# A change to a kernel

A Trainium2 kernel in raw Bass. Each change is traced through the code before it is run; then its result is given, and at the end why.

## The inputs

From the reference program:

~~~python
D_MODEL = 2048
BATCH = 1
SEQ = 256
DEPTH = 2
N_HEADS = 32
HEAD_DIM = 64
SWA_KV_HEADS = 4
SWA_WINDOW = 128
Q_BLOCK = 128
NSA_KV_HEADS = 4
CMP_LEN = 32
CMP_STRIDE = 16
CMP_HIDDEN = 512
SEL_LEN = 64
SEL_TOPK = 16
NSA_WINDOW = 512
D_FF = 5632
CONV_WIDTH = 3
RMS_EPS = 1e-6
MASK_VALUE = -1e30
FORCE_VALUE = 1e30
N_MIXERS = 2
N_SWA_LAYERS = (DEPTH + 1) // 2
N_NSA_LAYERS = DEPTH // 2
SWA_IN = N_HEADS * HEAD_DIM + 2 * SWA_KV_HEADS * HEAD_DIM
NSA_IN = N_HEADS * HEAD_DIM + 6 * NSA_KV_HEADS * HEAD_DIM + 3 * N_HEADS
F32 = jnp.float32
kernel_name = 'hybrid_swa_sink_nsa_convffn'
_drawn_inputs = setup_inputs
def setup_inputs(seed: int = 0) -> dict:
    key = jax.random.key(seed)
    ks = iter(jax.random.split(key, 32))
    def rnd(shape, scale):
        return jax.random.normal(next(ks), shape, jnp.float32) * scale
    HD = N_HEADS * HEAD_DIM
    return {
        'x': rnd((BATCH, SEQ, D_MODEL), 1.0),
        'norm_g': 1.0 + rnd((DEPTH, 4, D_MODEL), 0.02),
        'swa_w_in': rnd((N_SWA_LAYERS, D_MODEL, SWA_IN), D_MODEL ** -0.5),
        'swa_b_in': rnd((N_SWA_LAYERS, SWA_IN), 0.02),
        'swa_sinks': rnd((N_SWA_LAYERS, N_HEADS), 0.5),
        'swa_w_o': rnd((N_SWA_LAYERS, HD, D_MODEL), HD ** -0.5),
        'swa_b_o': rnd((N_SWA_LAYERS, D_MODEL), 0.02),
        'nsa_w_in': rnd((N_NSA_LAYERS, D_MODEL, NSA_IN), D_MODEL ** -0.5),
        'nsa_cmp_pe': rnd((N_NSA_LAYERS, 2, CMP_LEN, HEAD_DIM), 0.1),
        'nsa_cmp_w1': rnd((N_NSA_LAYERS, 2, CMP_LEN * HEAD_DIM, CMP_HIDDEN), (CMP_LEN * HEAD_DIM) ** -0.5),
        'nsa_cmp_b1': rnd((N_NSA_LAYERS, 2, CMP_HIDDEN), 0.02),
        'nsa_cmp_w2': rnd((N_NSA_LAYERS, 2, CMP_HIDDEN, HEAD_DIM), CMP_HIDDEN ** -0.5),
        'nsa_cmp_b2': rnd((N_NSA_LAYERS, 2, HEAD_DIM), 0.02),
        'nsa_w_o': rnd((N_NSA_LAYERS, HD, D_MODEL), HD ** -0.5),
        'ffn_w_gate': rnd((DEPTH, D_MODEL, D_FF), D_MODEL ** -0.5),
        'ffn_w_up': rnd((DEPTH, D_MODEL, D_FF), D_MODEL ** -0.5),
        'ffn_conv_w': rnd((DEPTH, CONV_WIDTH, D_FF), CONV_WIDTH ** -0.5),
        'ffn_conv_b': rnd((DEPTH, D_FF), 0.02),
        'ffn_w_down': rnd((DEPTH, D_FF, D_MODEL), D_FF ** -0.5),
    }
def setup_inputs(seed=0):
    import zlib
    import numpy as np
    out = dict(_drawn_inputs(seed))
    spreads = {}
    factors = {'nsa_cmp_b1': 6.862, 'nsa_cmp_b2': 4.131, 'ffn_conv_b': 3.557}
    for name, (base, spread) in spreads.items():
        noise = np.random.default_rng([zlib.crc32(name.encode()), seed]).standard_normal(out[name].shape)
        drawn = base * np.exp(spread * noise) if base else spread * noise
        out[name] = jnp.asarray(drawn.astype(out[name].dtype))
    for name, factor in factors.items():
        out[name] = (out[name] * factor).astype(out[name].dtype)
    return out
~~~

## The kernel

This version passes the check below. Parts that the changes do not touch are left out, as marked.

~~~python
from contextlib import ExitStack
import numpy as np
import concourse.bass as bass
from concourse import mybir
F32 = mybir.dt.float32
F32R = mybir.dt.float32r
ALU = mybir.AluOpType
ACT = mybir.ActivationFunctionType
P = 128
S = 256
D = 2048
F = 5632
# ... lines 13 to 16 left out
KT = D // P
FT = F // P
UNIT = 512
UT = UNIT // P
NF = F // UNIT
CK = 2
CW = CK * UNIT
RING = 4
CH = KT // CK
CHF = FT // CK
FC = CK * P
# ... lines 28 to 34 left out
TT = S // P
NP = 16
KV0, Q0, O0, FF0, DN0 = 0, 1, 5, 9, 31
KC1, KS1, KW1, WK1, WV1, Q1, O1, FF1, DN1 = 35, 36, 37, 38, 39, 40, 44, 48, 70
# ... lines 39 to 43 left out
TURNED_SUMS = 2
X_BANKS = 3
BLOCKS = 16
LAG = 2
FIRST_SLOT = 3
# ... lines 49 to 58 stand in the diff
CHUNKS = first_chunk(UNITS)
MIXED_AT = first_chunk(KS1)
def used_up(u, c=CH - 1):
    return MIXED_AT + MIXED.index((u, c)) + 1
# ... lines 63 to 66 left out
def halves_before(u):
    without = [b for base in (O0, DN0, O1, DN1) for b in range(base, base + 4)]
# ... lines 69 to 127 left out
def build_program(nc, x, gains, stream, b_in, b_o, sinks, conv, pe, b1, w2, b2k, b2v, w_gates, out):
    with ExitStack() as ctx:
        def sb(name, shape, dt=F32, c=ctx):
            return c.enter_context(nc.sbuf_tensor(name, [P] + shape if isinstance(shape, list) else shape, dt))
        def sem(name):
            return ctx.enter_context(nc.semaphore(name))
        sets = [ctx.enter_context(nc.psum_tensor(f"set{i}", [P, UT, 512], F32)) for i in range(2)]
# ... lines 135 to 137 left out
        norm_banks = [sets[0], sets[1], sets[0], sets[1], sets[1]]
# ... lines 139 to 174 left out
        with ExitStack() as c:
            bo_rows = sb("bo_rows", [D], F32, c)
            gain_rows = sb("gain_rows", [D], F32, c)
# ... lines 178 to 187 left out
        with ExitStack() as c:
            out_f = sb("out_f", [KT, S], F32, c)
        with ExitStack() as c:
# ... lines 191 to 228 left out
            with ExitStack() as c2:
                wg_raw = sb("wg_raw", [KT, 96], F32, c2)
# ... lines 231 to 254 left out
        half_ready, evacuated = sem("half_ready"), sem("evacuated")
        const_in, late_in, filled = sem("const_in"), sem("late_in"), sem("filled")
        gains_in, rows_in, bo_in = sem("gains_in"), sem("rows_in"), sem("bo_in")
        x_in = [sem(f"x_in{c}") for c in range(CH)]
        post_in = sem("post_in")
        rows_turned = sem("rows_turned")
        q_scaled = sem("q_scaled")
# ... lines 262 to 267 stand in the diff
        r_spread, rnorm_ready = sem("r_spread"), sem("rnorm_ready")
        y_first, y_scaled = sem("y_first"), sem("y_scaled")
        y_part_sum, y_part_ready, y_root, y_inverse = sem("y_part_sum"), sem("y_part_ready"), sem("y_root"), sem("y_inverse")
        k_dup_ready, v_turned, v_ready = sem("k_dup_ready"), sem("v_turned"), sem("v_ready")
# ... lines 272 to 293 left out
        out_ready, out_done = sem("out_ready"), sem("out_done")
        diag_part = sem("diag_part")
# ... lines 296 to 300 left out
        def turn_bank(c, kt, t):
            return 2 if c == 0 and kt == 1 else t if c == 0 else c % 2
        def turned_half(n):
            return [norm_banks[n][:, t, t * P:(t + 1) * P] for t in range(TT)]
        def h_before(n):
            return CH * n
# ... lines 307 to 339 left out
        def before_in_set(u):
            for v in range(u - 1, -1, -1):
                if set_of(v) == set_of(u):
                    return v
            return None
        block = ctx.enter_context(nc.Block())
        @block.sync
        def _(sp):
# ... lines 348 to 353 left out
            def x_chunk(c):
                sp.dma_start(xT[:, c * CK:(c + 1) * CK], x[:, c * CK:(c + 1) * CK]).then_inc(x_in[c], 16)
            x_chunk(0)
            for j in range(CK):
                sp.dma_start(raw[:, 0, j * UNIT:(j + 1) * UNIT],
                             stream[0][:, j * UNIT:(j + 1) * UNIT]).then_inc((raw_first, raw_in[0])[j], 16)
            for s in range(1, RING):
                x_chunk(s)
                sp.dma_start(raw[:, s, :], stream[s]).then_inc(raw_in[s], 16)
            for s in range(RING):
                x_chunk(RING + s)
            sp.dma_start(post_sb[:, 0:4], gains.rearrange("p (n two) k -> p n two k", two=2)[:, :, 1]).then_inc(post_in, 16)
            sp.dma_start(post_sb[:, 4], b_o).then_inc(post_in, 16)
            for s in range(RING):
                sp.wait_ge(lo_ready, s + 1)
                sp.dma_start(raw[:, s, :], stream[RING + s]).then_inc(raw_in[s], 16)
            for dst, src in consts:
                sp.dma_start(dst, src).then_inc(const_in, 16)
            turns = stream.rearrange("(n s) p c -> n s p c", s=RING)
            def fetch_run(lo, hi):
                with sp.Fori(0, (hi - lo) // RING) as n:
                    for s in range(RING):
                        sp.wait_ge(lo_ready, n * RING + (lo - RING + s + 1))
                        sp.dma_start(raw[:, s, :], turns[n + lo // RING, s]).then_inc(raw_in[s], 16)
            def fetch_outputs(o):
                for n, (k, c) in enumerate(PAIR_ORDER):
                    g = first_chunk(o) + n
                    sp.wait_ge(lo_ready, g - RING + 1)
                    sp.dma_start(raw[:, g % RING, :], stream[first_chunk(o + k) + c]).then_inc(raw_in[g % RING], 16)
# ... lines 383 to 385 left out
            for n, (u, c) in enumerate(MIXED):
                g = MIXED_AT + n
                sp.wait_ge(lo_ready, g - RING + 1)
                sp.dma_start(raw[:, g % RING, :], stream[first_chunk(u) + c]).then_inc(raw_in[g % RING], 16)
            fetch_run(MIXED_AT + len(MIXED), first_chunk(O1))
            fetch_outputs(O1)
            fetch_run(first_chunk(O1 + 2), CHUNKS)
# ... lines 393 to 399 stand in the diff
            nc.gpsimd.memset(eps[:], EPS).then_inc(filled, 1)
            nc.gpsimd.memset(ident[:], 0.0).then_inc(filled, 1)
            pool.wait_ge(filled, 3)
            nc.gpsimd.affine_select(out=ident[:], in_=ident[:], compare_op=ALU.not_equal, fill=1.0, base=0,
# ... lines 404 to 422 left out
            def bias_tables(layer):
# ... lines 424 to 427 left out
                for i in range(HPG):
                    slope = float(np.exp2(np.float32(-8.0 * (i + 1) / NH)))
                    step(nc.gpsimd.tensor_scalar(bias[:, i, :], dist[:], slope, 1.0, ALU.mult, ALU.mult))
# ... lines 431 to 464 left out
            for layer in range(2):
                if layer == 1:
                    pool.wait_ge(chunk_used, first_chunk(KC1))
# ... lines 468 to 476 left out
                def normalize(m):
# ... lines 478 to 483 left out
                    pool.sem_inc(passed_pool, 1)
                    ends = (0, P, CAUSAL)
                    for h, s in enumerate(pair_heads(layer, m)):
                        i, kind = attention_items(layer)[s]
                        if kind == "swa":
# ... lines 489 to 492 left out
                            nc.gpsimd.tensor_scalar(e[:, P:S], e[:, P:S], recip[:, n, h, 1:2], 1.0, ALU.mult,
                                                    ALU.mult).then_inc(probs_ready, 1)
# ... lines 495 to 507 left out
                def next_bias(m):
# ... lines 509 to 511 left out
                    for h, s in enumerate(pair_heads(layer, m)):
# ... lines 513 to 516 left out
                        pool.sem_inc(passed_pool, 1)
                        t = bias_c[:].rearrange("p a b n -> p (a b n)") if kind == "cmp" else bias[:, i, :]
                        nc.gpsimd.tensor_scalar(t, t, 0.25, 1.0, ALU.mult, ALU.mult).then_inc(bias_ready, 1)
# ... lines 520 to 536 left out
        def _(pe):
            mm = nc.tensor.matmul
            def chunk(c, last_c, g, slot, u, rhs, width, kt0, at, tile_before=None, spread=0, low_ready=0):
                w = width
                for j in range(CK):
# ... lines 542 to 549 left out
                    if first and low_ready:
                        pe.wait_ge(lo_ready, g + 1)
                        for t in range(UT):
                            if t >= CK and set_of(u) == 0:
                                pe.wait_ge(evacuated, UT * (u - 1) + CK * (t - 1))
                            elif at is not None:
                                pe.wait_ge(evacuated, at + t)
# ... lines 557 to 559 left out
                        for t in range(UT):
                            mm(sets[set_of(u)][:, t, w:2 * w], whi[:, slot, t * P:(t + 1) * P], r[:, w:2 * w], start=False,
                               stop=False)
                        continue
                    if u == KV0 and j == 0 and c < last_c:
# ... lines 565 to 572 left out
                        if c == 0:
                            pe.wait_ge(h_ready, 1)
                            pe.wait_ge(lo_ready, 1)
                        continue
                    for t in range(UT + 1):
                        if t < UT:
                            if tile_before and t % CK == 0:
                                tile_before(c * UT + j * CK + t // CK)
                            if c == 0 and j == 0 and at is not None:
                                pe.wait_ge(evacuated, at + t)
# ... lines 583 to 592 left out
                            if t < UT:
                                high(t)
                            if t > 0:
                                last = low(t - 1)
# ... lines 597 to 603 stand in the diff
                    g0 = first_chunk(u) + c
                    if waits:
                        waits(c)
                    chunk(c, n - 1, more_g + g0, g0 % RING, u, lambda kt: source[:, kt, :], width, CK * c, at,
# ... lines 608 to 610 left out
            def token_chunk(u, k, source, c, g, tile_before=None):
# ... lines 612 to 616 left out
                for m, (j, t, i) in enumerate(turns):
                    kt = CK * c + j
                    cols = slice(j * UNIT, (j + 1) * UNIT)
                    if tile_before and m % 3 == 0:
                        tile_before(m // 3)
                    if kt == 0 and i == 0:
                        pe.wait_ge(evacuated, UT * (u if u == O1 else u - 1))
                    if m == 0:
                        pe.wait_ge(lo_ready, g + 1)
                    part = slice(S * (i == 2) + t * P, S * (i == 2) + (t + 1) * P)
                    w = wlo if i == 1 else whi
                    final = kt == CK * n - 1 and i == 2
                    ins = mm(sets[0][:, CK * (k % 2) + t, :], source[:, kt, part], w[:, g % RING, cols],
# ... lines 630 to 644 left out
                                (lambda tile, n=n: before(n * UT + tile)) if n * UT <= LAST_SLOT else None)
            def turn_x(n, c):
                if n == 0:
                    pe.wait_ge(x_in[c], 16)
# ... lines 649 to 655 stand in the diff
                if n == 4 and c >= UT:
                    pe.wait_ge(out_ready, c - UT + 1)
                for kt in range(CK):
                    for t in range(TT):
                        if c == 0 and 1 <= n < 4:
                            if kt == 0 and t == 1:
                                ins.then_inc(x_half_turned, 1)
                                keep_busy(1)
                                pe.wait_ge(x_half, TT * n)
                            if kt == 1 and t == 0:
                                ins.then_inc(x_half_turned, 1)
                                pe.wait_ge(x_ready, CH * (n - 1) + 1)
                        if n == 0:
# ... lines 669 to 675 stand in the diff
            def h_waits(n):
                def waits(c):
                    if n > 0 and c == 0:
                        pe.wait_ge(h_hi_half, n)
# ... lines 680 to 684 left out
                    elif c + 1 < CH:
                        turn_x(n, c + 1)
                    pe.wait_ge(h_ready, h_before(n) + c + 1)
                return waits
# ... lines 689 to 696 stand in the diff
                    mm(sets[1][:, UT - 1, 0:P], ones[:], ident[:], start=True, stop=True)
            def warm_up():
                for _ in range(FIRST_PRODUCTS):
                    mm(sets[1][:, UT - 1, 0:P], ones[:], ones[:], start=True, stop=True)
            def spread_r(n):
                if n == 0:
                    pe.wait_ge(post_in, 32)
                    nc.tensor.transpose(norm_banks[0][0:5 * KT, UT - 1, S:S + P], post_sb[:].rearrange("p a b -> p (a b)"),
                                        ident[:])
                pe.wait_ge(diag_ready, n + 1)
                mm(norm_banks[n][:, UT - 1, 0:S], ones[:], diag[:].rearrange("p a b -> p (a b)"), start=True,
                   stop=True).then_inc(r_spread, 1)
            def q_chunk(u, c, g, banks, tile_before=None):
                slot = g % RING
                for j in range(CK):
                    kt = CK * c + j
                    r = hs[:, kt, :]
                    if kt == KT - 1 or kt == 0 and u > Q1:
# ... lines 715 to 717 left out
                    for n, (t, i) in enumerate(turns):
                        if tile_before and n % 6 == 0:
                            tile_before(c * UT + j * CK + n // 6)
                        if kt == 0 and n == 0:
                            if u in (Q0 + 1, KW1):
                                pe.wait_ge(rnorm_ready, 1 if u < KW1 else 3)
                            if u in (Q0 + 2, Q0 + 3):
                                pe.wait_ge(evacuated, UT * (u - 1))
                            if u in (Q1, Q1 + 1):
                                pe.wait_ge(evacuated, UT * ((KW1 if u == Q1 else KS1) + 1))
                        if kt == 0 and n in (0, 6) and u in (Q1 + 2, Q1 + 3):
                            pe.wait_ge(evacuated, UT * (u - 1) + (2 if n == 0 else 4))
                        if j == 0 and n == 0:
                            pe.wait_ge(lo_ready, g + 1)
                        cols = slice(j * UNIT + t * P, j * UNIT + (t + 1) * P)
# ... lines 733 to 745 left out
            def attention(layer, host):
# ... lines 747 to 752 left out
                def scores(m, n):
# ... lines 754 to 761 left out
                    if kind == "cmp":
                        for p in range(HPG // 2):
                            pe.wait_ge(evacuated, UT * (q0 + g) + p + 1)
# ... lines 765 to 768 left out
                    if kind == "swa":
                        pe.wait_ge(evacuated, UT * (q0 + g) + i // 2 + 1)
# ... lines 771 to 869 left out
            def compress_chunk(u, c, g):
                n = u - WK1
                if c == 0:
                    pe.wait_ge(block_ready, n + 1)
                    pe.wait_ge(pads_ready, n + 1)
                    pe.wait_ge(evacuated, UT * (KC1 + 1))
# ... lines 876 to 890 left out
            def gate_products(c):
                o = sets[1][0:96, 1, :]
                if c == 0:
                    pe.wait_ge(wg_ready, 1)
                    pe.wait_ge(evacuated, UT * (KC1 + 1))
# ... lines 896 to 955 left out
            for layer in range(2):
# ... lines 957 to 964 left out
                else:
                    turn_x(n, 0)
                    unit(KC1, hs, waits=h_waits(n), tile_before=mid_chunk(n), low_ready=n)
# ... lines 968 to 998 left out
            def tail_tiles(c):
                for kt in range(CK):
                    for t in range(TT):
                        yield (t, slice(kt * P, (kt + 1) * P), sets[1][:, c, kt * S + t * P:kt * S + (t + 1) * P])
# ... lines 1003 to 1016 stand in the diff
        def _(act):
            A = nc.scalar.activation
            def split(g0, more=0, turn=0):
                slot = g0 % RING
# ... lines 1021 to 1023 left out
                A(whi[:, slot, :], raw[:, slot, :], ACT.Copy).then_inc(hi_ready, 1)
            def loop_terms(lp):
                return (lp[0] * lp[1], lp[0] * (lp[1] // RING * 16), lp[0] * lp[2]) if lp else (0, 0, 0)
            def unit_first_half(u, lp=None, bias_of=None, scale=1.0, width=S, by_tile=False):
# ... lines 1028 to 1030 left out
                if bias_of is None:
                    if scale == 1.0 and not by_tile:
                        A(half[:, st, :, 0:width], sets[st][:, :, 0:width], ACT.Copy).then_inc(half_ready, UT)
                    else:
                        for t in range(UT):
                            A(half[:, st, t, :], sets[st][:, t, 0:S], ACT.Copy, scale=scale).then_inc(half_ready, 1)
                else:
                    for t in range(UT):
                        A(half[:, st, t, :], sets[st][:, t, 0:S], ACT.Identity, bias=bias_of(t),
                          scale=scale).then_inc(half_ready, 1)
            def unit(u, evac, lp=None, done=RING, after_split=None, norm_next=False):
                more, turn, _ = loop_terms(lp)
                n = CHF if (DN0 <= u < DN0 + 4 or u >= DN1) else CH
# ... lines 1044 to 1052 left out
            def load_sqrt():
                A(spare[:], eps[:], ACT.Sqrt)
            def take_root(k):
                act.wait_ge(total_sq, k + 1)
                A(root[:], sq_total[:], ACT.Sqrt, bias=eps[:], scale=1.0 / D).then_inc(root_ready, 1)
            def square_x(n, q):
                if n > 0:
                    act.wait_ge(x_ready, CH * (n - 1) + CK * (q + 1))
                else:
                    act.wait_ge(x_copied, CK * (q + 1))
                for t in range(TT):
                    if q > 0:
                        act.wait_ge(x_squared, 8 * n + 2 * (q - 1) + t + 1)
                    elif n > 0:
# ... lines 1067 to 1072 stand in the diff
                for kt in range(CK):
                    if c == 0 and kt == 0:
# ... lines 1075 to 1080 stand in the diff
                    ins = A(hs[:, c * CK + kt, 0:S], norm_banks[n][:, turn_bank(c, kt, 0), kt * S:(kt + 1) * S], ACT.Copy,
                            scale=g_sb[:, gain, c * CK + kt:c * CK + kt + 1])
                ins.then_inc(h_hi_ready, 1)
            def high_of_x(c):
                act.wait_ge(x_in[c], 16)
                for kt in range(CK):
                    k = c * CK + kt
                    ins = A(hs[:, k, 0:S], xT[:, k, :], ACT.Copy, scale=g_sb[:, 0, k:k + 1])
# ... lines 1089 to 1091 left out
            def bias_kv(which):
                act.wait_ge(summed, which + 1)
                t = (k_raw, v_raw)[which]
                for f in range(2):
                    b = 16 + 2 * which + f
                    A(t[:, 0, f, :], t[:, 0, f, :], ACT.Identity, bias=b_in_sb[:, b:b + 1]).then_inc(kv_biased, 1)
            def split_first():
                for j in range(CK):
                    act.wait_ge((raw_first, raw_in[0])[j], 16)
                    A(whi[:, 0, j * UNIT:(j + 1) * UNIT], raw[:, 0, j * UNIT:(j + 1) * UNIT],
                      ACT.Copy).then_inc((hi_first, hi_ready)[j], 1)
# ... lines 1103 to 1137 left out
            def y_evac(u, n, k):
                biased = O0 <= u < O0 + 4
                def evac():
                    for t in range(TT):
                        act.wait_ge(y_first if t == 0 else chunk_used, 4 * n + k + 1 if t == 0 else end_of(u))
                        src = sets[0][:, CK * (k % 2) + t, :]
                        if biased:
                            act.wait_ge(evacuated, UT * u + CK * (t + 1))
# ... lines 1146 to 1151 left out
                        A(dst, src, ACT.Square, accum_out=sq_y[:, t, k:k + 1]).then_inc(y_squared, 1)
# ... lines 1153 to 1158 left out
            def attention(layer, host):
# ... lines 1160 to 1163 left out
                def copy_turned(m, h):
                    act.wait_ge(probs_turned, item(layer, m, h) + 1)
                    if pair_item(layer, m)[1] == "cmp":
# ... lines 1167 to 1169 left out
                        A(turned_c[:, 0, :], ps_turned[:, 0:S], ACT.Copy).then_inc(turned_copied, 1)
# ... lines 1171 to 1177 left out
                    A(turned[:, n, h, 0:wide], ps_turned[:, 0:wide], ACT.Copy).then_inc(turned_copied, 1)
                def copy_scores(m):
                    g = group_pair(layer, m)[0]
                    act.wait_ge(cmp_scored, g + 1)
                    A(scored_c[:], ps_scores[0][1][:, 0:S], ACT.Copy).then_inc(cmp_copied, 1)
                def exponents(m, h):
                    g, n = group_pair(layer, m)
                    i, kind = attention_items(layer)[attention_pairs(layer)[n][h]]
                    if kind == "cmp":
                        act.wait_ge(cmp_step, g * 6 + 3)
                        A(probs_c[:], probs_c[:], ACT.Exp, scale=-1.0).then_inc(exp_ready, 1)
# ... lines 1189 to 1200 left out
                def pair_high(m):
# ... lines 1202 to 1204 left out
                    A(os_[:, g * 4 + p, 0:S], ps_o[:, 0:S], ACT.Copy).then_inc(o_hi_ready, 1)
                def twin_high(m):
                    act.wait_ge(o_ready, items_through(layer, m + 1))
                    A(os_[:, m:m + 2, 0:S], ps_o[:].rearrange("p (a s) -> p a s", a=2), ACT.Copy).then_inc(o_hi_ready, 2)
# ... lines 1209 to 1251 left out
            for layer in range(2):
# ... lines 1253 to 1264 left out
                def block_high(n):
                    act.wait_ge(block_built, n + 1)
                    A(blocks[n][:, :, 0, 0:GROUPS * NC], block_f[:], ACT.Copy).then_inc(block_hi, 1)
                def gate_weights_high():
                    act.wait_ge(late_in, 64)
                    A(wg_split[:, :, 0, :], wg_raw[:], ACT.Copy).then_inc(wg_hi, 1)
                def copy_z(n):
# ... lines 1272 to 1276 left out
                    A(z_sb[:], sets[1][:, 3 * n, :], ACT.Copy).then_inc(z_ready, 1)
                def copy_gates():
                    act.wait_ge(gate_dot, 1)
                    A(gate_t[0:96, :], sets[1][0:96, 1, 0:S], ACT.Copy).then_inc(gate_half, 1)
# ... lines 1281 to 1288 left out
                def copy_values():
                    for w in range(2):
                        act.wait_ge(v_turned, 2 + w)
                        A(v_nat[:, w].rearrange("p a b -> p (a b)"), sets[1][:, 1 - w, :], ACT.Copy).then_inc(v_ready, 1)
                def after_values():
                    if layer == 0:
                        act.wait_ge(v_turned, 1)
                        A(v_nat[:, 0].rearrange("p a b -> p (a b)"), sets[1][:, 0, :], ACT.Copy).then_inc(v_ready, 1)
# ... lines 1297 to 1309 left out
                    A(vc_all[0:GROUPS * NC, :], ps_o[0:GROUPS * NC, 0:HD], ACT.Copy).then_inc(vc_ready, 1)
                def q_bias(u):
                    if layer == 1:
                        return
                    for t in range(UT):
                        act.wait_ge(prepared, 2)
                        act.wait_ge(q_scaled, UT * (u - Q0) + t + 1)
                        A(qg[:, t, :], qg[:, t, :], ACT.Identity,
                          bias=b_q[:, UT * (u - Q0) + t:UT * (u - Q0) + t + 1]).then_inc(evacuated, 1)
                def copy_repeated():
                    act.wait_ge(vc_rep_done, 1)
                    A(vc_rep[:, 0, :], sets[1][:, 0, 0:GROUPS * HD], ACT.Copy).then_inc(vc_rep_hi, 1)
# ... lines 1322 to 1350 left out
                else:
                    unit(q0, lambda: q_bias(q0), after_split=after_split)
                    act.wait_ge(rows_turned, 1)
                    act.dma_start(rows.rearrange("n (k f) -> (n k) f", f=P), post_rows[0:5 * KT, :]).then_inc(rows_made, 16)
# ... lines 1355 to 1359 left out
                act.dma_start(gain_rows[:], rows[n].partition_broadcast(P)).then_inc(rows_in, 16)
# ... lines 1361 to 1367 left out
                def ffn_pair(ff, lp, f, first=False):
# ... lines 1369 to 1374 left out
                    A(gate[:], gate[:], ACT.Silu).then_inc(gate_ready, 1)
# ... lines 1376 to 1380 left out
                    A(hid[:, bass.ds(f * UT, UT), 0:S], gate[:], ACT.Copy).then_inc(hid_hi, 1)
# ... lines 1382 to 1384 left out
                act.wait_ge(chunk_used, first_chunk(dn))
                act.dma_start(gain_rows[:], rows[n + 1].partition_broadcast(P)).then_inc(rows_in, 16)
                load_sqrt()
                for k in range(4):
# ... lines 1389 to 1398 stand in the diff
            def split(g0, more=0):
                slot = g0 % RING
                dve.wait_ge(hi_ready, more + (g0 + 1))
                V.tensor_tensor(wlo[:, slot, :], raw[:, slot, :], whi[:, slot, :].bitcast(F32),
# ... lines 1403 to 1405 left out
            def unit(u, evac, lp=None, done=RING, after_split=None, norm_next=False):
                more, _ = loop_terms(lp)
                n = CHF if (DN0 <= u < DN0 + 4 or u >= DN1) else CH
# ... lines 1409 to 1417 left out
            def add_halves(u, dst, lp=None, scale=None, width=S):
                _, more_e = loop_terms(lp)
                st = set_of(u)
                for t in range(UT):
                    dve.wait_ge(half_ready, more_e + (halves_before(u) + t + 1))
                    b, h = sets[st][:, t, width:2 * width], half[:, st, t, 0:width]
                    if scale is None:
                        ins = V.tensor_tensor(dst(t), h, b, ALU.add)
                    else:
                        ins = V.scalar_tensor_tensor(dst(t), b, scale, h, ALU.mult, ALU.add)
                    ins.then_inc(evacuated, 1)
# ... lines 1429 to 1438 left out
            def part_of_y(n):
                V.tensor_reduce(y_part[:], sq_y[:, :, 0:3], mybir.AxisListType.X, ALU.add).then_inc(y_part_sum, 1)
                dve.wait_ge(y_part_sum, n + 1)
                V.tensor_scalar(y_part[:], y_part[:], 1.0 / D, EPS, ALU.mult, ALU.add).then_inc(y_part_ready, 1)
# ... lines 1443 to 1446 left out
            def low_of_h(n, gain, c):
                dve.wait_ge(*((h_hi_half, n) if c == 0 else (h_hi_ready, h_before(n) + c + 1)))
                for kt in range(CK):
                    if c == 0 and kt == 1:
                        ins.then_inc(h_half, 1)
                        dve.wait_ge(h_hi_ready, h_before(n) + 1)
                    k = c * CK + kt
                    if k == 0:
                        for t, src in enumerate(turned_half(n)):
                            at_t = slice(t * P, (t + 1) * P)
                            ins = V.scalar_tensor_tensor(hs[:, 0, S:2 * S][:, at_t], src, g_sb[:, gain, 0:1],
                                                         hs[:, 0, at_t].bitcast(F32), ALU.mult, ALU.subtract)
                        continue
                    ins = V.scalar_tensor_tensor(hs[:, k, S:2 * S], norm_banks[n][:, turn_bank(c, kt, 0), kt * S:(kt + 1) * S],
                                                 g_sb[:, gain, k:k + 1], hs[:, k, 0:S].bitcast(F32),
                                                 ALU.mult, ALU.subtract)
                ins.then_inc(h_ready, 1)
# ... lines 1464 to 1467 left out
            def low_of_x(c):
# ... lines 1469 to 1475 left out
                ins.then_inc(h_ready, 1)
            def copy_x(c):
                dve.wait_ge(x_turned, c + 1)
                V.tensor_copy(x_sb[:, c].rearrange("p t f -> p (t f)"), norm_banks[0][:, c % X_BANKS, :]).then_inc(x_copied, 1)
# ... lines 1480 to 1504 left out
            def after_q0_split(c):
# ... lines 1506 to 1511 left out
                if c == RING + 3:
                    dve.wait_ge(const_in, 16 * N_CONST)
                    V.tensor_scalar(b_q[:], b_in_sb[:, 0:16], -HD ** -0.5, None, ALU.mult).then_inc(prepared, 1)
                    V.tensor_scalar(neg_sinks[:], sinks_sb[:], -1.0, None, ALU.mult).then_inc(prepared, 1)
# ... lines 1516 to 1523 left out
            def scale_y(u, n, k, t):
                cols = slice(k * UNIT, (k + 1) * UNIT)
                gain = gain_rows[:, cols].rearrange("p (a f) -> p a f", a=CK)
                part = y[:, CK * k:CK * (k + 1), t, :]
                dve.wait_ge(y_squared, 8 * n + 2 * k + t + 1)
                if O0 <= u < O0 + 4:
                    V.tensor_tensor(part, part, gain, ALU.mult).then_inc(y_scaled, 1)
                    return
                V.tensor_tensor(part, sets[0][:, CK * (k % 2) + t, :].rearrange("p (a f) -> p a f", a=CK), gain,
                                ALU.mult).then_inc(evacuated, CK)
            def y_evac(u, n, k):
                def evac():
# ... lines 1536 to 1539 left out
                    if O0 <= u < O0 + 4:
                        bias_row = bo_rows[:, k * UNIT:(k + 1) * UNIT].rearrange("p (a f) -> p a f", a=CK)
                        for t in range(TT):
                            dve.wait_ge(y_first if t == 0 else chunk_used, 4 * n + k + 1 if t == 0 else end_of(u))
                            V.tensor_tensor(y[:, CK * k:CK * (k + 1), t, :],
                                            sets[0][:, CK * (k % 2) + t, :].rearrange("p (a f) -> p a f", a=CK), bias_row,
                                            ALU.add).then_inc(evacuated, CK)
# ... lines 1547 to 1551 left out
            def add_y(lo, hi, done, by, f=slice(0, FC)):
                for t in range(TT):
                    ins = V.scalar_tensor_tensor(x_sb[:, lo:hi, t, f], y[:, lo:hi, t, f], r_token[:, t:t + 1],
                                                 x_sb[:, lo:hi, t, f], ALU.mult, ALU.add)
                ins.then_inc(done, by)
            def norms(n, u_last, gain, u=None):
                if n == 0:
                    dve.wait_ge(y_scaled, 7)
# ... lines 1560 to 1565 stand in the diff
                    else:
                        dve.wait_ge(evacuated, UT * (u_last + 1))
                if u is None:
                    for t in range(TT):
                        inverse_of_y(n, t)
                        V.tensor_scalar(diag[:, t, :], ident[:], r_token[:, t:t + 1], None, ALU.mult).then_inc(diag_part, 1)
                        ins = V.scalar_tensor_tensor(x_sb[:, 2, t, :], y[:, 2, t, :], r_token[:, t:t + 1], x_sb[:, 2, t, :],
                                                     ALU.mult, ALU.add)
                    ins.then_inc(x_ready, 1)
                    for c in range(3, CH):
# ... lines 1576 to 1581 stand in the diff
                    inverse_of_y(n, t)
# ... lines 1583 to 1598 stand in the diff
                split(g0 + 6)
                low_of_h(n + 1, gain, 5)
                split(g0 + 7)
                token_sum(sq_x, x_squared, 8 * (n + 2))
                low_of_h(n + 1, gain, 6)
                token_inverse(n + 1)
                make_diag()
                low_of_h(n + 1, gain, 7)
            def spread_to_rnorm(n):
                dve.wait_ge(r_spread, n + 1)
                if n == 0:
                    V.tensor_copy(post_rows[0:5 * KT, :], norm_banks[0][0:5 * KT, UT - 1, S:S + P]).then_inc(rows_turned, 1)
                V.tensor_copy(rnorm[:], norm_banks[n][:, UT - 1, 0:S]).then_inc(rnorm_ready, 1)
                dve.wait_ge(rnorm_ready, n + 1)
            def times_r(u, t, k):
                dve.wait_ge(evacuated, UT * (u + 1))
                V.tensor_tensor(t, t, row_of_r(t.shape[1]), ALU.mult).then_inc(summed, 1)
                dve.wait_ge(summed, k)
            def attention(layer, host):
# ... lines 1618 to 1621 left out
                def add_bias(m, h):
# ... lines 1623 to 1641 left out
                    dve.sem_inc(passed_dve, 1)
# ... lines 1643 to 1650 left out
                def reciprocals(m):
# ... lines 1652 to 1654 left out
                    if kind == "cmp":
# ... lines 1656 to 1662 left out
                        V.tensor_tensor(sum_c[:], sum_c[:], gates_c, ALU.mult).then_inc(cmp_step, 1)
                        dve.wait_ge(cmp_step, g * 6 + 6)
                        V.tensor_tensor(probs_c[:], probs_c[:], sum_c[:].unsqueeze(3).to_broadcast([P, TT, HPG, NP]),
                                        ALU.mult).then_inc(cmp_probs, 1)
# ... lines 1667 to 1761 left out
            for layer in range(2):
# ... lines 1763 to 1780 left out
                def read_kv(n):
                    dve.wait_ge(chunk_used, used_up((KS1, KW1)[n]))
                    for k, t in enumerate((k_raw, v_raw)):
                        V.tensor_tensor(t[:, n], sets[0][:, 2 * n + k, :].rearrange("p (f s) -> p f s", f=2), row_of_r(2),
                                        ALU.mult).then_inc(evacuated, 2)
                    dve.wait_ge(evacuated, UT * ((KS1, KW1)[n] + 1))
                    dve.sem_inc(summed, 1)
                def sum_gates():
                    dve.wait_ge(gate_half, 1)
                    V.tensor_tensor(gate_t[0:96, :], gate_t[0:96, :], sets[1][0:96, 1, S:2 * S], ALU.add).then_inc(gate_summed, 1)
                    dve.wait_ge(gate_summed, 1)
                    V.tensor_tensor(gate_t[0:96, :], gate_t[0:96, :], rnorm[0:96, :], ALU.mult).then_inc(gate_scaled, 1)
# ... lines 1793 to 1801 left out
                def q_evac(u, halves=(0, 1)):
                    g = u - q0
                    for half_unit in halves:
# ... lines 1805 to 1812 left out
                        V.scalar_tensor_tensor(qg[:, 2 * half_unit:2 * half_unit + 2, :],
                                               bank.rearrange("p (t s) -> p t s", t=2), -HD ** -0.5, row_of_r(2),
                                               ALU.mult, ALU.mult).then_inc(evacuated if layer == 1 else q_scaled, 2)
# ... lines 1816 to 1948 left out
~~~

## The check

Each version is built for the chip and then run in the instruction-level simulator with its race detector on. The run must end, and the outputs must be finite and agree with the reference within bounds. A version can fail by a data race, a semaphore race, a deadlock, NaN or inf, wrong values, a read of memory that it has not written, or a refusal by the build. The simulator fills memory that was never written with NaN and refuses most reads of bytes that still belong to an earlier tile.

## Change 1, to the kernel above

~~~diff
--- before.py
+++ after.py
@@ -49,10 +49,10 @@
 COMPRESSED, COMPRESSED_TURNED = -1, -2
 LAST_SLOT = 47
 PAIR_ORDER = [(0, c) for c in range(5)] + [(1, 0), (0, 5)] + [(1, c) for c in range(1, 6)] + [(0, 6), (0, 7), (1, 6), (1, 7)]
-IDLE_PRODUCTS = (4, 3)
+IDLE_PRODUCTS = (4, 3, 9)
 BLOCK_SPLITS = (8, 10, 12, 14)
 FIRST_PRODUCTS = 10
-OUT_PARTS = [(0, 4, 2), (4, 8, 4), (8, 12, 6), (12, 14, 7), (14, 15, 8), (15, 16, 9)]
+OUT_PARTS = [(0, 4, 2), (4, 8, 4), (8, 12, 6), (12, 14, 7), (14, 15, 8)]
 def first_chunk(u):
     longer = min(max(u - DN0, 0), 4) + min(max(u - DN1, 0), 4)
     return CH * u + (CHF - CH) * longer
@@ -262,6 +262,7 @@
         rows_made, x_copied, kv_biased = sem("rows_made"), sem("x_copied"), sem("kv_biased")
         prepared = sem("prepared")
         x_half, x_half_turned, h_hi_half, h_half = sem("x_half"), sem("x_half_turned"), sem("h_hi_half"), sem("h_half")
+        last_copied, last_y_copied, last_scaled = sem("last_copied"), sem("last_y_copied"), sem("last_scaled")
         x_ready, x_turned, h_hi_ready, h_ready = sem("x_ready"), sem("x_turned"), sem("h_hi_ready"), sem("h_ready")
         x_squared, y_squared, total_sq = sem("x_squared"), sem("y_squared"), sem("total_sq")
         root_ready, r_ready, diag_ready = sem("root_ready"), sem("r_ready"), sem("diag_ready")
@@ -393,7 +394,9 @@
             for lo, hi, copies in OUT_PARTS:
                 sp.wait_ge(out_ready, copies)
                 sp.dma_start(out[:, lo:hi], out_f[:, lo:hi]).then_inc(out_done, 16)
-            sp.wait_ge(out_done, 16 * len(OUT_PARTS))
+            sp.wait_ge(last_copied, 1)
+            sp.dma_start(out[:, KT - 1:KT], out_f[:, KT - 1:KT]).then_inc(out_done, 16)
+            sp.wait_ge(out_done, 16 * (len(OUT_PARTS) + 1))
         @block.gpsimd
         def _(pool):
             nc.gpsimd.memset(ones[:], 1.0).then_inc(filled, 1)
@@ -597,7 +600,7 @@
                 last.then_inc(chunk_used, 1)
             def unit(u, source, lp=None, width=S, waits=None, tile_before=None, after_chunk=None, spread=0, low_ready=0):
                 n = CH
-                v = before_in_set(u)
+                v = DN0 - 1 if u == KC1 else before_in_set(u)
                 more_g, more_e = (lp[0] * lp[1], lp[0] * lp[2]) if lp else (0, 0)
                 at = None if v is None else more_e + (UT * v + 1)
                 for c in range(n):
@@ -649,7 +652,7 @@
                     if c >= X_BANKS:
                         pe.wait_ge(x_copied, c - X_BANKS + 1)
                 elif n < 4 and c == 0:
-                    keep_busy(0)
+                    keep_busy(0 if n > 1 else 2)
                     pe.wait_ge(x_half, TT * (n - 1) + 1)
                 else:
                     pe.wait_ge(x_ready, CH * (n - 1) + c + 1 - (TURNED_SUMS if n == 4 else 0))
@@ -669,7 +672,10 @@
                             o = norm_banks[n][:, c % X_BANKS, t * S + kt * P:t * S + (kt + 1) * P]
                             src = xT[:, c * CK + kt, t * P:(t + 1) * P]
                         else:
-                            o = norm_banks[n][:, c % UT if n == 4 else turn_bank(c, kt, t), kt * S + t * P:kt * S + (t + 1) * P]
+                            b = turn_bank(c, kt, t) if n < 4 else 0 if (c, kt) == (CH - 1, 1) else c % UT
+                            if (n, c, kt) == (4, CH - 1, 1):
+                                pe.wait_ge(out_ready, UT + 1)
+                            o = norm_banks[n][:, b, kt * S + t * P:kt * S + (t + 1) * P]
                             src = x_sb[:, c, t, kt * P:(kt + 1) * P]
                         ins = nc.tensor.transpose(o, src, ident[:])
                 ins.then_inc(x_turned, 1)
@@ -689,8 +695,9 @@
             def mid_chunk(n):
                 def before(tile):
                     if tile == CK:
+                        pe.wait_ge(h_ready, h_before(n) + 1)
+                    if tile == CK + 1:
                         turn_x(n, 1)
-                        pe.wait_ge(h_ready, h_before(n) + 1)
                 return before
             def keep_busy(k):
                 for _ in range(IDLE_PRODUCTS[k]):
@@ -1003,14 +1010,13 @@
             for c in range(TURNED_SUMS):
                 for n, (t, f, o) in enumerate(tail_tiles(c)):
                     mm(o, x_sb[:, c, t, f], ident[:], start=n == 0, stop=False)
-            for half_of in range(TT):
-                pe.wait_ge(diag_part, half_of + 1)
-                for c in range(TURNED_SUMS):
+            for c in range(TURNED_SUMS):
+                for half_of in range(TT):
+                    pe.wait_ge(diag_part, half_of + 1)
                     for n, (t, f, o) in enumerate(tail_tiles(c)):
                         if t == half_of:
                             ins = mm(o, y[:, c, t, f], diag[:, t, :], start=False, stop=n == CK * TT - 1)
-                    if half_of == TT - 1:
-                        ins.then_inc(x_turned, 1)
+                ins.then_inc(x_turned, 1)
             for c in range(TURNED_SUMS, CH):
                 turn_x(4, c)
         @block.scalar
@@ -1067,6 +1073,11 @@
                         act.wait_ge(y_squared, 8 * n - 1 + t)
                     A(unread[:, t, :].rearrange("p (a f) -> p a f", a=CK), x_sb[:, q * CK:(q + 1) * CK, t, :], ACT.Square,
                       accum_out=sq_x[:, t, q:q + 1]).then_inc(x_squared, 1)
+            def copy_last_y(n):
+                A(y[:, 3 * CK:4 * CK, 1, :], sets[0][:, CK + 1, :].rearrange("p (a f) -> p a f", a=CK),
+                  ACT.Copy).then_inc(last_y_copied, 1)
+                act.wait_ge(last_y_copied, 1)
+                act.sem_inc(evacuated, CK)
             def high_of_h(n, gain, c):
                 if c > 0:
                     act.wait_ge(x_turned, CH * n + c + 1)
@@ -1075,6 +1086,8 @@
                         for t, src in enumerate(turned_half(n)):
                             act.wait_ge(x_half_turned, TT * (n - 1) + t + 1)
                             ins = A(hs[:, 0, t * P:(t + 1) * P], src, ACT.Copy, scale=g_sb[:, gain, 0:1])
+                            if t == 0 and n == 3:
+                                copy_last_y(n - 1)
                         ins.then_inc(h_hi_half, 1)
                         act.wait_ge(x_turned, CH * n + 1)
                         continue
@@ -1389,10 +1402,10 @@
                     unit(dn + k, y_evac(dn + k, n + 1, k), norm_next=k == 3)
             for c in range(CH):
                 act.wait_ge(x_turned, CH * 4 + c + 1)
-                for part in [slice(0, CK)] if c < CH - 1 else [slice(0, 1), slice(1, 2)]:
-                    A(out_f[:, c * CK + part.start:c * CK + part.stop, :],
-                      norm_banks[4][:, c % UT, part.start * S:part.stop * S].rearrange("p (a s) -> p a s", s=S),
-                      ACT.Copy).then_inc(out_ready, 1)
+                part = slice(0, CK if c < CH - 1 else 1)
+                A(out_f[:, c * CK:c * CK + part.stop, :],
+                  norm_banks[4][:, c % UT, 0:part.stop * S].rearrange("p (a s) -> p a s", s=S),
+                  ACT.Copy).then_inc(out_ready, 1)
         @block.vector
         def _(dve):
             V = nc.vector
@@ -1560,6 +1573,13 @@
                 else:
                     dve.wait_ge(evacuated, UT * u_last + CK)
                 def last_y():
+                    if n == 2:
+                        part = y[:, 3 * CK:4 * CK, 1, :]
+                        gain_part = gain_rows[:, 3 * UNIT:4 * UNIT].rearrange("p (a f) -> p a f", a=CK)
+                        dve.wait_ge(last_y_copied, 1)
+                        V.tensor_tensor(part, part, gain_part, ALU.mult).then_inc(last_scaled, 1)
+                        dve.wait_ge(last_scaled, 1)
+                        return
                     scale_y(u_last, n, 3, 1)
                     if n == 0:
                         dve.wait_ge(y_scaled, 8)
@@ -1576,6 +1596,8 @@
                         add_y(c, c + 1, x_ready, 1)
                         if c == 4:
                             last_y()
+                    dve.wait_ge(x_turned, CH * 5)
+                    V.tensor_copy(out_f[:, KT - 1, :], norm_banks[4][:, 0, S:2 * S]).then_inc(last_copied, 1)
                     return
                 g0 = first_chunk(u)
                 for t in range(TT):
@@ -1583,16 +1605,17 @@
                     V.scalar_tensor_tensor(x_sb[:, 0, t, 0:P], y[:, 0, t, 0:P], r_token[:, t:t + 1], x_sb[:, 0, t, 0:P],
                                            ALU.mult, ALU.add).then_inc(x_half, 1)
                 add_y(0, 1, x_ready, 1, slice(P, FC))
-                last_y()
                 low_of_h(n + 1, gain, 0)
                 add_y(1, 2, x_ready, 1)
-                add_y(2, 4, x_ready, 2)
+                add_y(2, 3, x_ready, 1)
                 low_of_h(n + 1, gain, 1)
+                last_y()
+                add_y(3, 4, x_ready, 1)
+                low_of_h(n + 1, gain, 2)
                 split(g0 + 3)
-                low_of_h(n + 1, gain, 2)
                 add_y(4, 6, x_ready, 2)
+                low_of_h(n + 1, gain, 3)
                 split(g0 + 4)
-                low_of_h(n + 1, gain, 3)
                 add_y(6, 8, x_ready, 2)
                 split(g0 + 5)
                 low_of_h(n + 1, gain, 4)
~~~

### Trace

1. The hunks in order.
- Constants: `IDLE_PRODUCTS` gains 9; `OUT_PARTS` loses `(15, 16, 9)`.
- New semaphores `last_copied`, `last_y_copied`, `last_scaled`.
- SP: output tile 15 leaves after `last_copied`.
- `unit`: for KC1, `v = DN0 - 1`.
- `turn_x`: `keep_busy(2)` for n = 1; for n = 4, c = 7, kt = 1 goes to bank 0 behind `out_ready` 5.
- `mid_chunk`: wait at tile 2, turn at tile 3.
- Tail: the loops over c and half are swapped.
- ACT: `copy_last_y`, called from `high_of_h` at n = 3, t = 0, adds CK to `evacuated`.
- ACT output loop: one copy per chunk, half a copy at c = 7.
- DVE: `last_y` for n == 2 works on y in SBUF; a last `out_f` copy; `norms` is reordered.

2. Output counts. ACT now increments `out_ready` once per c, 8 in all. The `OUT_PARTS` waits are 2, 4, 6, 7, 8, and (14,15,8) needs c = 7. Six DMAs give 96, and `16 * (len(OUT_PARTS) + 1)` is 96. The out ranges 0..15 plus `KT - 1:KT` cover all 16 tiles.

3. Is bank 0 free for the last transposes? Chunks 0 and 4 used bank 0. PE waits `out_ready` ≥ 4 for c = 7 and ≥ 5 before kt = 1; the fifth copy is chunk 4. Bank 3 held chunk 3, the fourth copy. Columns are `kt*S + t*P` = 256..511, and DVE reads `[:, 0, S:2 * S]`. ACT reads bank 3 columns 0..255 at the same time; a different bank, so no collision. `x_turned` reaches 8 per norm; for n = 4 it is 2 + 6, so 40 = `CH * 5` arrives with the final transpose. Matmuls complete in order (the Trainium skill, "TensorE: Matmul & The Clock Gate"), so that increment covers both banks. PE waits on ACT's chunk 4 copy, which needs only `x_turned` 37. There is no cycle.

4. DVE writes `out_f[:, 15, :]`. `out_f` may share addresses with `gain_rows`, since both come from closed stacks. The last read of `gain_rows` is `last_y` at c == 4 on DVE; then x_ready, PE and `x_turned` 40 come back to DVE, so the write follows. SP reads after `last_copied`. An F32 copy from PSUM to SBUF is legal on DVE.

5. Tail swap. For each bank c, the x products start with n = 0 and clear the bank's bits; the other column tiles then overwrite. The y products add t = 0 tiles, then t = 1, ending with n = 3, `stop`. The wait on `diag_part` 1 then 2 precedes the use of each diag half; for c = 1 it is already met. `ins` after half 1 is the bank's last product. Bank 0 is finished when ACT reads it while PE fills bank 1. Order and sums hold.

6. `copy_last_y(2)`: source `sets[0][:, 3, :]`, y for k = 3, t = 1. Are the products complete? ACT's own `y_evac` waited `chunk_used` ≥ `end_of(u)` for t = 1. Shapes: 512 as (2, 256) into `y[:, 6:8, 1, :]`. Earlier DVE reads of y lie before x_half, which reached PE and then ACT through `x_half_turned`. Is anyone else in bank 3? `norm_banks[3]` is sets[1], `keep_busy` writes sets[1], and DVE no longer reads bank 3 for n = 2. FF1 writes sets[0] bank 3 at t = 3 after `evacuated` ≥ UT*(u-1)+4, reached only with ACT's CK. ACT waits `last_y_copied` before its `sem_inc`, so that sequencer-side increment is a real completion signal, as the skill's warning on trailing increments asks.

7. Can ACT's increment meet a wait meant for DVE's? DVE waits `UT * u_last + CK`, then issues x_half; PE transposes after x_half; ACT copies after `x_half_turned` 5. So ACT's CK always follows DVE's. The next DVE increments, for FF1, need FF1's products, which themselves need that count. The order is total.

8. DVE side for n = 2: it waits `last_y_copied`, multiplies in place, increments `last_scaled`, waits, and `add_y(6, 8)` follows. y columns 6 and 7 are first used there; `add_y(4, 6)` does not touch them. `gain_rows` is refilled only after `chunk_used` ≥ first_chunk(dn), much later.

9. Reordered `norms`; could it deadlock? `low_of_h(.., 0)` needs h_hi_half, given after ACT's t = 1 copy, and for FF1 the t = 3 evacuation count came before it. h_ready +1 opens PE tile 2; `add_y(1, 2)` gives x_ready +2; PE at tile 3 turns chunk 1; ACT makes its high part; `low_of_h(.., 1)` ends. Turn 2 at waits(1) needs x_ready +3, from `add_y(2, 3)` before low 1. Turn 3 at waits(2) needs +4, from `add_y(3, 4)` before low 2. Turn 4 at waits(3) needs +5, from `add_y(4, 6)` before low 3. Low 3 needs turn 3, which only needs chunk 1 finished, not `split(g0 + 3)`. Low 4 needs turn 4, after chunk 2. The increments total 8.

10. KC1: `last_y` for n = 1 now follows low 1, so any wait by KC1 on UT*34+3 or +4 would block before tile 3. With v = 30 the waits are 121..124, long met. Is that enough for the memory? KC1 lies in sets[1] (`gate_products` waits for KC1's evacuation before writing there), and the DN0 outputs are read from sets[0]. The last FF0 unit, 30, is covered by 124. DVE's late read of sets[0] bank 3 meets transposes for n = 2 in banks 0, 1, 2 only; `spread_r(2)` writes bank 3 after diag_ready, which follows `last_y`. For n = 0, both O0+3 banks are evacuated by the bias additions before norms, so FF0's t = 3 wait does not depend on `last_y`.

11. `mid_chunk`: turn 1 overwrites bank 1, whose chunk 0 half was read by ACT and DVE; h_ready +1 at tile 2 orders this. kt = 1 products begin at tile 2 after that same wait. Nine idle products for n = 1 write the bank `keep_busy` already used in sets[1].

12. ACT's order of `square_x` against `high_of_h` is left out (1103 to 1137). `square_x(n, 1)` needs x_ready +4, which now comes after low 1; if it stood before `high_of_h(.., 1)`, DVE and ACT would block. The printed lines do not show such an order.

13. Weighing: no fault follows from the printed code. The riskiest new access is ACT's read of sets[0] bank 3 with the shared `evacuated` increment, closed by `act.wait_ge(last_y_copied, 1)` and PE's wait for UT*(u-1)+4. The remaining risk is a hang through the unseen ACT order. The forecast is a pass.

Verdict before the run: it passes the check (chance of passing: 80 in 100).

### Result

The version passed the check.

## Why change 1 passed

A near version failed with a data race:

~~~text
PsumBankConflict: PSUM bank conflict (core 0): Activation READ(set1) and the earlier DVE READ(set1) both use PSUM bank 7, partitions 0-31, and nothing orders them: the earlier instruction is DVE instruction #2038 and engine Activation is only synchronized with DVE instructions through #2037.
Prior Instruction I-14635 : DVE TensorCopy wait:S[x_turned]>=40 out=[dt.float32@out_f_set+3840:[[4096, 128], [1, 256]]] in=[dt.float32@set1_set+1792:[[2048, 128], [1, 256]]]  update:S[last_copied]++1
[cut]
~~~

From that version to this one:

~~~diff
--- before.py
+++ after.py
@@ -673,5 +673,8 @@
                             src = xT[:, c * CK + kt, t * P:(t + 1) * P]
                         else:
-                            o = norm_banks[n][:, c % UT if n == 4 else turn_bank(c, kt, t), kt * S + t * P:kt * S + (t + 1) * P]
+                            b = turn_bank(c, kt, t) if n < 4 else 0 if (c, kt) == (CH - 1, 1) else c % UT
+                            if (n, c, kt) == (4, CH - 1, 1):
+                                pe.wait_ge(out_ready, UT + 1)
+                            o = norm_banks[n][:, b, kt * S + t * P:kt * S + (t + 1) * P]
                             src = x_sb[:, c, t, kt * P:(kt + 1) * P]
                         ins = nc.tensor.transpose(o, src, ident[:])
@@ -1595,5 +1598,5 @@
                             last_y()
                     dve.wait_ge(x_turned, CH * 5)
-                    V.tensor_copy(out_f[:, KT - 1, :], norm_banks[4][:, (CH - 1) % UT, S:2 * S]).then_inc(last_copied, 1)
+                    V.tensor_copy(out_f[:, KT - 1, :], norm_banks[4][:, 0, S:2 * S]).then_inc(last_copied, 1)
                     return
                 g0 = first_chunk(u)
~~~

The easiest place to break is the last chunk of the output. ACT now copies only tile 14 (`part = slice(0, CK if c < CH - 1 else 1)`), while DVE copies tile 15 into `out_f[:, KT - 1, :]`. Both start once `x_turned` reaches 40, with no wait between them, so they may read PSUM together.

In the near version, both halves of chunk 7 lay in bank `(CH - 1) % UT` = 3 of `sets[1]`, at disjoint columns. The message names that bank as bank 7: the Activation read is unordered with DVE instruction #2038, the TensorCopy that increments `last_copied`. The rule comes from the message and from the Trainium skill's page "PSUM — Partial Sum Buffer": two engines must not use one bank and quadrant together, reads included, whatever the columns.

Here `0 if (c, kt) == (CH - 1, 1) else c % UT` puts the second half in bank 0, and DVE reads `norm_banks[4][:, 0, S:2 * S]`. ACT's last read stays in bank 3.

Bank 0 still held chunk 4, so `pe.wait_ge(out_ready, UT + 1)` holds the transposes until ACT's fifth copy. DVE's wait for `x_turned` 40 follows those transposes, so ACT's chunk 4 read is ordered before DVE's read too. ACT's chunk 4 copy needs only `x_turned` 37, so no cycle arises.

The trace in hindsight. The forecast was right. Step 3 decided it: "a different bank, so no collision", together with `out_ready` 5, `x_turned` 37 and 40, all of which recount correctly. Step 13 ranked the `copy_last_y` read as the riskiest access; the near run shows a fault at the split last chunk instead, which step 3 had already closed. 

Step 12 rested on left-out lines for the ACT order of `square_x`; the pass settles that this order does not hang in the simulator. Step 4 guessed that `out_f` may share addresses with `gain_rows`, and step 10 inferred KC1's set because `set_of` is not printed; the pass reports no race at either place. Behaviour on the chip was not run.

To carry over. When the evacuation of one PSUM tile is split between ACT and DVE, check that their halves lie in different banks or different quadrants, or that a semaphore orders the reads, since disjoint columns do not help. If a half moves to another bank, check that the bank's previous reader has finished.
